# A change to a kernel

A Trainium2 kernel in Tile. Each change is traced through the code before it is run; then its result is given, and at the end why.

## The inputs

From the reference program:

~~~python
D_MODEL = 2048
BATCH = 1
SEQ = 512
DEPTH = 2
D_MIX = D_MODEL
CONV_W = D_MIX // 4
CONV_K = 3
SB_HEADS = 8
SB_HD = 128
SB_W = SB_HEADS * SB_HD
SB_BLOCK = 128
GLA_HEADS = 4
GLA_W = D_MIX - CONV_W - SB_W
GLA_DV = GLA_W // GLA_HEADS
GLA_DK = GLA_DV // 2
GLA_LR = 16
GLA_TAU = 16.0
GLA_CHUNK = 64
EPS = 1e-6
IN_SPLITS = (CONV_W,) * 4 + (SB_W,) * 4 + (GLA_HEADS * GLA_DK,) * 2 + (GLA_W,) * 2 + (GLA_LR,)
N_IN = sum(IN_SPLITS)
kernel_name = "hybrid_conv_stickbreak_gla_parallel"
_drawn_inputs = setup_inputs
def setup_inputs(seed: int = 0) -> dict:
    key = jax.random.key(seed)
    ks = jax.random.split(key, 12)
    f32 = jnp.float32
    n = lambda k, shape: jax.random.normal(k, shape, f32)
    x = n(ks[0], (BATCH, SEQ, D_MODEL))
    norm_g = 1.0 + 0.02 * n(ks[1], (DEPTH, D_MODEL))
    w_in = n(ks[2], (DEPTH, D_MODEL, N_IN)) * D_MODEL ** -0.5
    conv_w = n(ks[3], (DEPTH, CONV_K, CONV_W)) * CONV_K ** -0.5
    conv_b = 0.02 * n(ks[4], (DEPTH, CONV_W))
    sb_qn_g = 1.0 + 0.02 * n(ks[5], (DEPTH, SB_HD))
    sb_kn_g = 1.0 + 0.02 * n(ks[6], (DEPTH, SB_HD))
    gla_w_up = n(ks[7], (DEPTH, GLA_LR, GLA_HEADS * GLA_DK)) * GLA_LR ** -0.5
    gla_b_up = 0.02 * n(ks[8], (DEPTH, GLA_HEADS * GLA_DK))
    gla_on_g = 1.0 + 0.02 * n(ks[9], (DEPTH, GLA_DV))
    w_out = n(ks[10], (DEPTH, D_MIX, D_MODEL)) * (D_MIX ** -0.5) * 0.5
    return {"x": x, "norm_g": norm_g, "w_in": w_in, "conv_w": conv_w, "conv_b": conv_b,
            "sb_qn_g": sb_qn_g, "sb_kn_g": sb_kn_g, "gla_w_up": gla_w_up, "gla_b_up": gla_b_up,
            "gla_on_g": gla_on_g, "w_out": w_out}
def setup_inputs(seed=0):
    import zlib
    import numpy as np
    out = dict(_drawn_inputs(seed))
    spreads = {}
    factors = {'norm_g': 4.135,
     'conv_b': 26.472,
     'sb_qn_g': 35.278,
     'sb_kn_g': 35.661,
     'gla_b_up': 63.602,
     'gla_on_g': 64.0}
    for name, (base, spread) in spreads.items():
        noise = np.random.default_rng([zlib.crc32(name.encode()), seed]).standard_normal(out[name].shape)
        drawn = base * np.exp(spread * noise) if base else spread * noise
        out[name] = __import__('jax').numpy.asarray(drawn.astype(out[name].dtype))
    for name, factor in factors.items():
        out[name] = (out[name] * factor).astype(out[name].dtype)
    return out
~~~

## The kernel

This version passes the check below.

~~~python
import concourse.bass as bass
import concourse.tile as tile
from concourse import bass_isa, mybir
from concourse._compat import with_exitstack
F32 = mybir.dt.float32
F16 = mybir.dt.float16
BF16 = mybir.dt.bfloat16
I32 = mybir.dt.int32
U8 = mybir.dt.uint8
AF = mybir.ActivationFunctionType
ALU = mybir.AluOpType
AX = mybir.AxisListType
LNEXP = "natural_log_exp_and_others"
PSUM = bass.MemoryType.PSUM
DRAM = bass.MemoryType.DRAM
P = 128
EPS = 1e-6
TAU = 16.0
XBITS = 8.0
RED = bass_isa.ReduceOp
CV_H, CV_B, CV_C, CV_G = 0, 512, 1024, 1536
SB_Q, SB_K, SB_V, SB_G = 2048, 3072, 4096, 5120
GL_Q, GL_K, GL_V, GL_G, GL_LR = 6144, 6400, 6656, 7168, 7680
CHUNKS = ((((3, 0), (2, 512)), ((0, 0, 256), (1, 256, 256), (2, 512, 256), (3, 768, 128))),
          (((0, 0), (1, 128)), ((0, 0, 256), (1, 256, 128))))
@with_exitstack
def hybrid_trunk(ctx, tc, x, norm_g, w_in, conv_w, conv_b, sb_qn_g, sb_kn_g,
                 gla_w_up, gla_b_up, gla_on_g, w_out, out):
    nc = tc.nc
    V, S, G, T = nc.vector, nc.scalar, nc.gpsimd, nc.tensor
    depth, D = norm_g.shape
    seq = x.shape[1]
    KT = D // P
    NT = seq // P
    HK = KT // 2
    GW = 256
    LR = 16
    GX = GW + LR
    NG = D // GW
    const = ctx.enter_context(tc.tile_pool(name="const", bufs=1))
    stage = ctx.enter_context(tc.tile_pool(name="stage", bufs=3))
    wpool = ctx.enter_context(tc.tile_pool(name="wpool", bufs=3))
    big = ctx.enter_context(tc.tile_pool(name="big", bufs=4))
    work = ctx.enter_context(tc.tile_pool(name="work", bufs=2))
    small = ctx.enter_context(tc.tile_pool(name="small", bufs=2))
    psp = ctx.enter_context(tc.tile_pool(name="psp", bufs=3, space=PSUM))
    psz = ctx.enter_context(tc.tile_pool(name="psz", bufs=2, space=PSUM))
    psm = ctx.enter_context(tc.tile_pool(name="psm", bufs=1, space=PSUM))
    dram = ctx.enter_context(tc.tile_pool(name="dram", bufs=1, space=DRAM))
    uid = [0]
    def nm(s):
        uid[0] += 1
        return f"{s}_{uid[0]}"
    def sm(n, tag, bufs=None):
        return small.tile([P, n], F32, tag=tag, name=nm(tag), bufs=bufs)
    def wk(shape, tag, bufs=None, dt=F32):
        return work.tile(shape, dt, tag=tag, name=nm(tag), bufs=bufs)
    def newbig(tag, shape, dt):
        return big.tile(shape, dt, tag="big", name=nm(tag))
    def bank(pool, tag):
        return pool.tile([P, 512], F32, tag=tag, name=nm("ps" + tag))
    def bank2():
        return psz.tile([P, 2, 512], F32, tag="z", name=nm("psz"))
    S.preload_act_table_set(LNEXP)
    xin = x.rearrange("b s d -> (b s) d")
    xs = dram.tile([seq, D], F32, tag="xs", name="xs")
    xt = [newbig("x", [P, 2, D], F32) for _ in range(2)]
    def xload(t):
        nc.sync.dma_start(xt[t // 2][:, t % 2, :], xin[t * P:(t + 1) * P, :])
    grow = wk([4, D // 4], "e")
    nc.sync.dma_start(grow, norm_g[0].rearrange("(r c) -> r c", r=4))
    ngr = const.tile([P, depth, KT], F32, tag="ngr", name="ngr")
    S.dma_start(ngr, norm_g.rearrange("l (p k) -> p l k", k=KT))
    xload(0)
    ones = const.tile([P, 1], F32, tag="ones", name="ones")
    V.memset(ones, 1.0)
    epst = const.tile([P, 1], F32, tag="epst", name="epst")
    V.memset(epst, EPS)
    colno = wk([P, P], "gy", 1)
    V.tensor_tensor_scan(colno, ones.to_broadcast([P, P]), ones.to_broadcast([P, P]), -1.0, ALU.mult, ALU.add)
    parno = wk([P, 32], "raw", 1)
    V.transpose(parno, colno[:, :32])
    for q in range(1, 4):
        qs = slice(32 * q, 32 * q + 32)
        V.tensor_scalar(parno[qs], parno[qs], 32.0 * q, None, ALU.add)
    pno = parno[:, :1]
    ident = const.tile([P, P], F32, tag="ident", name="ident")
    V.tensor_scalar(ident, colno, pno, None, ALU.is_equal)
    LEV = [64, 32, 16, 8, 4, 2, 1, 0]
    masks = const.tile([P, len(LEV), P], U8, tag="masks", name="masks")
    def make_masks():
        bits = wk([P, 2, P], "e", dt=I32)
        V.tensor_copy(bits[:, 0, :], colno)
        V.tensor_copy(bits[:, 1, :], pno.to_broadcast([P, P]))
        V.tensor_tensor(bits[:, 0, :], bits[:, 0, :], bits[:, 1, :], ALU.bitwise_xor)
        far = bits[:, 1, :].bitcast(F32)
        V.tensor_copy(far, bits[:, 0, :])
        V.tensor_scalar(bits[:, 1, :], bits[:, 1, :], 0x7F800000, None, ALU.bitwise_and)
        for li, h in enumerate(LEV):
            V.tensor_scalar(masks[:, li, :], far, float(h), None, ALU.is_equal)
    avg = const.tile([P, P], F32, tag="avg", name="avg")
    G.memset(avg, 1.0 / P)
    lrT = const.tile([P, seq], F32, tag="lrT", name="lrT")
    G.memset(lrT, 0.0)
    wup = const.tile([P, depth, 256], F32, tag="wup", name="wup")
    G.memset(wup, 0.0)
    attd = const.tile([P, NT, 2, P], F32, tag="attd", name="attd")
    att16 = [const.tile([P, NT, 2, P], F16, tag=f"att{i}", name=f"att{i}") for i in range(2)]
    HT = P // 2
    src16 = [[const.tile([P, seq], F16, tag=f"src{b}{i}", name=f"src{b}{i}") for i in range(2)] for b in range(2)]
    tgt16 = [[const.tile([P, NT, 2, HT], F16, tag=f"tgt{b}{i}", name=f"tgt{b}{i}") for i in range(2)] for b in range(2)]
    G.memset(attd, 0.0)
    def gains(l):
        gb = [wk([P, D // 2], "g") for _ in range(2)]
        for h in range(2):
            S.dma_start(gb[h], norm_g[l, h * (D // 2):(h + 1) * (D // 2)].partition_broadcast(P))
        return gb
    NP = depth * (12 + 4 + 1 + 1 + 2 + 1)
    prow = wk([NP, P], "e")
    base = {}
    rows = []
    r = 0
    for nm_, ap, n in (
        ("cw", conv_w.rearrange("l j (k c) -> (l j k) c", c=P), depth * 12),
        ("cb", conv_b.rearrange("l (k c) -> (l k) c", c=P), depth * 4),
        ("qn", sb_qn_g, depth),
        ("kn", sb_kn_g, depth),
        ("bu", gla_b_up.rearrange("l (k c) -> (l k) c", c=P), depth * 2),
        ("on", gla_on_g, depth),
    ):
        rows.append((prow[r:r + n, :], ap))
        base[nm_] = r
        r += n
    rows.append((wup[:LR], gla_w_up.rearrange("l r c -> r l c")))
    par = const.tile([P, NP], F32, tag="par", name="par")
    def pcol(k, i):
        return par[:, base[k] + i:base[k] + i + 1]
    def allmax(src, n, tag):
        gm = sm(n, tag + "gm")
        G.partition_all_reduce(gm, src, P, RED.absmax)
        return gm
    def pow2(dst, m, lift, tag):
        c = sm(dst.shape[-1], tag + "pc")
        V.tensor_scalar(c, m, 2.0 ** -90, None, ALU.max)
        V.tensor_scalar(c.bitcast(I32), c.bitcast(I32), 0x7F800000, None, ALU.bitwise_and)
        V.tensor_scalar(dst, c, 2.0 ** lift, None, ALU.mult)
    def rsqrt(dst, src, scale, n, tag):
        r0 = sm(n, tag + "r0")
        S.activation(r0, src, AF.Ln, scale=scale, bias=epst)
        S.activation(r0, r0, AF.Exp, scale=-0.5)
        m = sm(n, tag + "rm")
        V.tensor_scalar(m, src, scale, EPS, ALU.mult, ALU.add)
        t = sm(n, tag + "rt")
        V.scalar_tensor_tensor(t, r0, -0.5, r0, ALU.mult, ALU.mult)
        V.tensor_tensor(t, t, m, ALU.mult)
        V.scalar_tensor_tensor(dst, t, 1.5, r0, ALU.add, ALU.mult)
    xun = const.tile([P, depth], F32, tag="xun", name="xun")
    kg = const.tile([P, depth], F32, tag="kg", name="kg")
    zun = const.tile([P, depth], F32, tag="zun", name="zun")
    nzun = const.tile([P, depth], F32, tag="nzun", name="nzun")
    nbu = const.tile([P, depth, 2], F32, tag="nbu", name="nbu")
    onmax = const.tile([P, depth], F32, tag="onmax", name="onmax")
    gmx = sm(depth, "gmx")
    V.tensor_reduce(gmx, ngr, AX.X, ALU.max, apply_absolute_value=True)
    gps = bank(psm, "m")
    T.transpose(gps[:depth, :P], gmx, ident)
    gtop = sm(depth + 1, "gtop")
    V.tensor_reduce(gtop[:depth, depth:], gps[:depth, :P], AX.X, ALU.max)
    V.tensor_scalar(gtop[:depth, :depth], ident[:depth, :depth], gtop[:depth, depth:], None, ALU.mult)
    T.matmul(gps[:, P:P + depth], ones[:depth].to_broadcast([depth, P]), gtop[:depth, :depth], start=True, stop=True)
    pow2(xun, gps[:, P:P + depth], -XBITS, "x")
    xsc = const.tile([P, depth], F32, tag="xsc", name="xsc")
    V.tensor_scalar(xsc.bitcast(I32), xun.bitcast(I32), -1.0, float(254 << 23), ALU.mult, ALU.add)
    gb = []
    sel = sm(4, "sel")[:4]
    V.tensor_scalar(sel, ident[:4, :4], xsc[:4, 0:1], None, ALU.mult)
    for h in range(2):
        ps = bank2()
        for i in range(2):
            r = 2 * h + i
            T.matmul(ps[:, i, :], sel[:, r:r + 1].to_broadcast([4, P]), grow, start=True, stop=True)
        gb.append(wk([P, D // 2], "g"))
        S.activation(gb[h], ps.rearrange("p a c -> p (a c)"), AF.Copy)
    identb = const.tile([P, P], BF16, tag="identb", name="identb")
    V.tensor_copy(identb, ident)
    negi = wk([P, P], "ga", dt=F16)
    V.tensor_scalar(negi, ident, -1.0, None, ALU.mult)
    cmask = const.tile([P, P], BF16, tag="cmask", name="cmask")
    V.tensor_scalar(cmask, colno, pno, -1e30, ALU.is_ge, ALU.mult)
    make_masks()
    for a in src16[0] + src16[1] + tgt16[0] + tgt16[1]:
        V.memset(a, 0.0)
    def layer_consts():
        pps = bank(psm, "m")
        T.transpose(pps[:, :NP], prow, ident[:NP, :NP])
        V.tensor_copy(par, pps[:, :NP])
        for l in range(depth):
            V.tensor_reduce(onmax[:, l:l + 1], pcol("on", l), AX.X, ALU.max, apply_absolute_value=True)
            V.tensor_scalar(onmax[:, l:l + 1], onmax[:, l:l + 1], float(P) ** 0.5, None, ALU.mult)
            gq = sm(2, "kg")
            V.scalar_tensor_tensor(gq[:, 0:1], pcol("qn", l), float(P) ** -0.5, pcol("kn", l), ALU.mult, ALU.mult)
            V.tensor_scalar(gq[:, 1:2], allmax(gq[:, 0:1], 1, "k"), 2.0 ** -20, None, ALU.max)
            pow2(zun[:, l:l + 1], gq[:, 1:2], -20.0, "k")
            V.tensor_scalar(nzun[:, l:l + 1], zun[:, l:l + 1], -1.0, None, ALU.mult)
            V.reciprocal(gq[:, 1:2], zun[:, l:l + 1])
            V.tensor_scalar(kg[:, l:l + 1], gq[:, 0:1], gq[:, 1:2], 2.0 ** -10, ALU.mult, ALU.mult)
            V.tensor_scalar(nbu[:, l, :], par[:, base["bu"] + 2 * l:base["bu"] + 2 * l + 2], -1.0, None, ALU.mult)
    specs = []
    for l in range(depth):
        for cols in ([(GL_V, GW)], [(GL_V + GW, GW), (GL_LR, LR)], [(GL_Q, GW)], [(GL_K, GW)],
                     [(GL_G, GW)], [(GL_G + GW, GW)]):
            specs.append((l, w_in, cols))
        conv = [[(l, w_in, [(c0 + j * GW, GW)]) for c0 in (CV_H, CV_C, CV_G, CV_B)] for j in range(2)]
        specs += conv[0]
        for j in range(4):
            for c0 in (SB_V, SB_G, SB_Q, SB_K):
                specs.append((l, w_in, [(c0 + j * GW, GW)]))
        specs += conv[1]
        for gi in range(NG):
            specs.append((l, w_out, [(gi * GW, GW)]))
    ratio = {}
    loaded = {}
    cursor = [0]
    def load(i):
        if i < 3:
            load_(i)
        else:
            with tc.high_priority():
                load_(i)
    staged, peak, scales = {}, {}, {}
    def fetch(i):
        l, src, cols = specs[i]
        staged[i] = st = []
        for h in range(2):
            s_ = stage.tile([P, HK, GX], F32, tag="st", name=nm("st"))
            o = 0
            for c0, w in cols:
                nc.sync.dma_start(
                    s_[:, :, o:o + w],
                    src[l, h * HK * P:(h + 1) * HK * P, c0:c0 + w].rearrange("(k p) n -> p k n", p=P))
                o += w
            st.append(s_)
    def wmax(i, h):
        n = sum(c[1] for c in specs[i][2])
        if h == 0:
            peak[i] = sm(2, "wm")
        V.tensor_reduce(peak[i][:, h:h + 1], staged[i][h][:, :, :n], AX.XY, ALU.max, apply_absolute_value=True)
    def wscale(i):
        l, src, cols = specs[i]
        gm = allmax(peak.pop(i), 2, "w")
        m = sm(1, "wq")
        V.tensor_tensor(m, gm[:, 0:1], gm[:, 1:2], ALU.max)
        p2 = sm(1, "wp")
        pow2(p2, m, -14.0, "w")
        sc = sm(1, "ws")
        V.reciprocal(sc, p2)
        u = sm(1, "wu", bufs=6)
        sw = None
        if src is w_out:
            sw = sm(8, "wsr")
            V.tensor_scalar(sw, ratio[l][0], sc, None, ALU.mult)
            V.tensor_tensor(u, p2, ratio[l][1], ALU.mult)
        else:
            V.tensor_tensor(u, p2, xun[:, l:l + 1], ALU.mult)
        loaded[i] = ([], u)
        scales[i] = (sc, sw)
    def wparts(i, h):
        sc, sw = scales[i]
        return [(slice(2 * j, 2 * j + 2), sw[:, h * 4 + j:h * 4 + j + 1]) for j in range(4)] \
            if sw is not None else [(slice(0, HK), sc)]
    def whi(i, h):
        n = sum(c[1] for c in specs[i][2])
        wh = wpool.tile([P, HK, GX], F16, tag="wh", name=nm("wh"))
        wl = wpool.tile([P, HK, GX], F16, tag="wl", name=nm("wl"))
        for ks, s_ in wparts(i, h):
            S.activation(wh[:, ks, :n], staged[i][h][:, ks, :n], AF.Copy, scale=s_)
        loaded[i][0].append((wh, wl))
    def wlo(i, h):
        n = sum(c[1] for c in specs[i][2])
        wh, wl = loaded[i][0][h]
        for ks, s_ in wparts(i, h):
            V.scalar_tensor_tensor(wl[:, ks, :n], staged[i][h][:, ks, :n], s_, wh[:, ks, :n],
                                   ALU.mult, ALU.subtract)
    def load_(i):
        fetch(i)
        for h in range(2):
            wmax(i, h)
        wscale(i)
        for h in range(2):
            whi(i, h)
            wlo(i, h)
    def weights():
        i = cursor[0]
        cursor[0] += 1
        for j in (i, i + 1):
            if j < len(specs) and j not in loaded:
                load(j)
        return loaded.pop(i)
    fetch(0)
    for t in range(1, NT):
        xload(t)
    fetch(1)
    for dst, ap in rows:
        nc.sync.dma_start(dst, ap)
    ssq = sm(NT * NG, "ssq").rearrange("p (t g) -> p t g", g=NG)
    xscale = {}
    def xnorm(l, t):
        tot = ssq[:, t, 0:1]
        if l:
            tot = sm(1, "xtot")
            V.tensor_reduce(tot, ssq[:, t, :], AX.X, ALU.add)
        rstd = sm(1, "xrstd")
        rsqrt(rstd, tot, 1.0 / D, 1, "x")
        if l:
            rs_ = sm(1, "xrs")
            V.tensor_tensor(rs_, rstd, xsc[:, l:l + 1], ALU.mult)
            rstd = rs_
        xscale[t] = rstd
    def xgain(t, h):
        xv = xt[t // 2][:, t % 2, h * (D // 2):(h + 1) * (D // 2)]
        V.scalar_tensor_tensor(xv, xv, xscale[t], gb[h], ALU.mult, ALU.mult)
    xps = {}
    def xhigh(t, h, dst):
        xv = xt[t // 2][:, t % 2, :]
        xps[t, h] = ps = bank2().rearrange("p a (k c) -> p (a k) c", c=P)
        for i in range(HK):
            k = h * HK + i
            T.matmul(ps[:, i, :], xv[:, k * P:(k + 1) * P], ident, start=i % 4 == 0, stop=True, is_transpose=True,
                     skip_group_check=True)
        S.activation(dst[0][:, t, h * HK:(h + 1) * HK, :], ps, AF.Copy)
    def xlow(t, h, dst, on_pe):
        ps = xps.pop((t, h))
        xh, xl = (a[:, t, h * HK:(h + 1) * HK, :] for a in dst)
        if not on_pe:
            V.tensor_tensor(xl, ps, xh, ALU.subtract)
            return
        for i in range(0, HK, 4):
            T.matmul(ps[:, i:i + 4, :], negi, xh[:, i:i + 4, :], start=False, stop=True, skip_group_check=True)
        S.activation(xl, ps, AF.Copy)
    def xprep(l, t, dst):
        xnorm(l, t)
        for h in range(2):
            xgain(t, h)
            xhigh(t, h, dst)
            xlow(t, h, dst, False)
    def halves(tag):
        return [newbig(tag, [P, NT, KT, P], F16) for _ in range(2)]
    mix = halves("x")
    def xsquare(t):
        jk = wk([P, D], "zw", dt=BF16)
        S.activation(jk, xt[t // 2][:, t % 2, :], AF.Square, accum_out=ssq[:, t, 0:1])
        xnorm(0, t)
    with tc.manual_schedule(engines={mybir.EngineType.DVE, mybir.EngineType.Activation}):
        xsquare(0)
        wmax(0, 0)
        xgain(0, 0)
        wmax(0, 1)
        xgain(0, 1)
        wscale(0)
        xhigh(0, 0, mix)
        whi(0, 0)
        xhigh(0, 1, mix)
        whi(0, 1)
        wlo(0, 0)
        xsquare(1)
        xlow(0, 0, mix, True)
        xlow(0, 1, mix, True)
        wlo(0, 1)
        xgain(1, 0)
        xgain(1, 1)
        xhigh(1, 0, mix)
        xhigh(1, 1, mix)
        xsquare(2)
        xlow(1, 0, mix, True)
        xlow(1, 1, mix, True)
        xgain(2, 0)
        xgain(2, 1)
        wmax(1, 0)
        xhigh(2, 0, mix)
        xhigh(2, 1, mix)
        xsquare(3)
        xlow(2, 0, mix, True)
        xlow(2, 1, mix, True)
        wmax(1, 1)
        xgain(3, 0)
        xgain(3, 1)
        wscale(1)
        xhigh(3, 0, mix)
        xhigh(3, 1, mix)
        whi(1, 0)
        xlow(3, 0, mix, True)
        xlow(3, 1, mix, True)
        wlo(1, 0)
        whi(1, 1)
        wlo(1, 1)
    for l in range(depth):
        last = l == depth - 1
        xh, xl = mix
        def project_cols():
            w, u = weights()
            ps = [bank(psp, "p") for _ in range(2)]
            for h in range(2):
                wh, wl = w[h]
                for c, o in enumerate(ps):
                    cs = slice(c * P, (c + 1) * P)
                    for kk in range(HK):
                        k = h * HK + kk
                        st_ = (h == 0 and kk == 0)
                        en = (h == 1 and kk == HK - 1)
                        T.matmul(o, wh[:, kk, cs], xh[:, :, k, :], start=st_, stop=False)
                        T.matmul(o, wh[:, kk, cs], xl[:, :, k, :], start=False, stop=False)
                        T.matmul(o, wl[:, kk, cs], xh[:, :, k, :], start=False, stop=en)
            return ps, u
        def tok_mm(o, ah, al, w, t, k, n, st_, en):
            wh, wl = w[k // HK]
            kk = k % HK
            T.matmul(o, ah[:, t, k, :], wh[:, kk, :n], start=st_, stop=False, skip_group_check=True)
            T.matmul(o, ah[:, t, k, :], wl[:, kk, :n], start=False, stop=False, skip_group_check=True)
            T.matmul(o, al[:, t, k, :], wh[:, kk, :n], start=False, stop=en, skip_group_check=True)
        def project_toks(ah, al, late=()):
            w, u = weights()
            ps = [bank(psp, "p") for _ in range(2)]
            rounds = [[k for k in range(h * HK, (h + 1) * HK) if k not in late] for h in range(2)] + [list(late)]
            lastk = [q for q in rounds if q][-1][-1]
            for ks in rounds:
                for t in range(NT):
                    o = ps[t // 2][:, (t % 2) * GW:(t % 2 + 1) * GW]
                    for k in ks:
                        tok_mm(o, ah, al, w, t, k, GW, k == 0 and t % 2 == 0, k == lastk)
            return ps, u
        def project_by_token(ah, al, n):
            w, u = weights()
            ps = []
            for t in range(NT):
                o = bank(psp, "p")
                for i, (a_, part) in enumerate(((ah, 0), (ah, 1), (al, 0))):
                    for k in range(KT):
                        T.matmul(o[:, :n], a_[:, t, k, :], w[k // HK][part][:, k % HK, :n],
                                 start=i == 0 and k == 0, stop=i == 2 and k == KT - 1)
                ps.append(o)
                yield t, o, u
        def gate(ps, u, mx=None):
            g = wk([P, 2, seq], "g")
            for c in range(2):
                y = wk([P, seq], "gy", 1)
                S.activation(y, ps[c], AF.Copy, scale=u)
                a = wk([P, seq], "ga")
                S.activation(a, y, AF.Abs)
                S.activation(a, a, AF.Exp, scale=-1.0)
                S.activation(a, a, AF.Ln, bias=1.0)
                V.scalar_tensor_tensor(a, y, 0.0, a, ALU.min, ALU.subtract)
                S.activation(a, a, AF.Exp)
                V.tensor_tensor(g[:, c, :], y, a, ALU.mult)
            if mx is not None:
                V.tensor_reduce(mx, g, AX.XY, ALU.max, apply_absolute_value=True)
            return g
        mix = halves("m")
        mh, ml = mix
        pmix = sm(8, "pmix")
        def mixscale(j, m, tag, top=11.0):
            pow2(pmix[:, j:j + 1], m, -top, tag)
            s_ = sm(1, tag + "smix")
            V.reciprocal(s_, pmix[:, j:j + 1])
            return s_
        def mixsplit(k, y, s_, t0=0):
            y3 = y.rearrange("p (t c) -> p t c", c=P)
            ts_ = slice(t0, t0 + y3.shape[1])
            S.activation(mh[:, ts_, k, :], y3, AF.Copy, scale=s_)
            V.scalar_tensor_tensor(ml[:, ts_, k, :], y3, s_, mh[:, ts_, k, :], ALU.mult, ALU.subtract)
        gv = [wk([P, 2, NT, GW], "v", dt=F16) for _ in range(2)]
        gu = sm(2, "gu")
        def split_v(v, t, o):
            S.activation(v[:, 0, t, :], o, AF.Copy, scale=2.0 ** -20)
            V.scalar_tensor_tensor(v[:, 1, t, :], o, 2.0 ** -20, v[:, 0, t, :], ALU.mult, ALU.subtract)
        for t, o, u in project_by_token(xh, xl, GW):
            split_v(gv[0], t, o[:, :GW])
        if l == 0:
            layer_consts()
        V.tensor_scalar(gu[:, 0:1], u, 2.0 ** 41, None, ALU.mult)
        tp = bank(psm, "m")
        for t, o, u in project_by_token(xh, xl, GX):
            split_v(gv[1], t, o[:, :GW])
            lr = sm(LR, "lr")
            V.tensor_scalar(lr, o[:, GW:GX], u, None, ALU.mult)
            T.transpose(tp[:LR, t * P:(t + 1) * P], lr, ident)
        V.tensor_scalar(gu[:, 1:2], u, 2.0 ** 41, None, ALU.mult)
        V.tensor_copy(lrT[:LR, :], tp[:LR, :])
        Pc = wk([P, 2, seq], "raw", 1)
        for p in range(2):
            gp = bank(psm, "m")
            T.matmul(gp, wup[:, l, p * P:(p + 1) * P], lrT, start=True, stop=True)
            bcol = par[:, base["bu"] + 2 * l + p:base["bu"] + 2 * l + p + 1]
            a = wk([P, seq], "ga")
            S.activation(a, gp, AF.Abs, bias=bcol)
            S.activation(a, a, AF.Exp, scale=-1.0)
            S.activation(a, a, AF.Ln, bias=1.0)
            r_ = wk([P, seq], "gy", 1)
            S.activation(r_, gp, AF.Relu, bias=nbu[:, l, p:p + 1], scale=-1.0)
            V.tensor_tensor(a, a, r_, ALU.add)
            for t in range(NT):
                ts_ = slice(t * P, (t + 1) * P)
                V.tensor_tensor_scan(Pc[:, p, ts_], ones.to_broadcast([P, P]), a[:, ts_], 0.0, ALU.mult, ALU.add)
        nT = sm(2 * NT, "nT").rearrange("p (a t) -> p a t", a=2)
        V.tensor_scalar(nT, Pc.rearrange("p a (t c) -> p a t c", c=P)[:, :, :, P - 1], -1.0 / TAU, None, ALU.mult)
        nT01 = sm(2, "nT01")
        V.tensor_tensor(nT01, nT[:, :, 0], nT[:, :, 1], ALU.add)
        qk = []
        qku = []
        for tag in ("qT", "kT"):
            ps, u = project_cols()
            mx = sm(2, tag + "mx")
            for c in range(2):
                V.tensor_reduce(mx[:, c:c + 1], ps[c], AX.X, ALU.max, apply_absolute_value=True)
            gm = allmax(mx, 2, tag)
            m = sm(1, tag + "m")
            V.tensor_tensor(m, gm[:, 0:1], gm[:, 1:2], ALU.max)
            p2 = sm(1, tag + "p2")
            pow2(p2, m, -14.0, tag)
            s_ = sm(1, tag + "s")
            V.reciprocal(s_, p2)
            o = wk([P, 2, seq], tag)
            for c in range(2):
                S.activation(o[:, c, :], ps[c], AF.Copy, scale=s_)
            qk.append(o)
            un = sm(1, tag + "un")
            V.tensor_tensor(un, p2, u, ALU.mult)
            qku.append(un)
        gq, gk = qk
        att_u = sm(1, "attu")
        V.tensor_scalar(att_u, qku[0], qku[1], 0.125, ALU.mult, ALU.mult)
        V.tensor_scalar(gu, gu, att_u, None, ALU.mult)
        gg, gsc = [], []
        for p in range(2):
            ps, u = project_cols()
            gmx = sm(1, "ggm")
            gg.append(gate(ps, u, gmx))
            m = sm(1, "gb")
            V.tensor_tensor(m, gmx, onmax[:, l:l + 1], ALU.mult)
            gsc.append(mixscale(6 + p, m, "g"))
        def split_src(e, dst, b):
            hi, lo = (dst(a) for a in src16[b])
            S.activation(hi, e, AF.Copy)
            V.tensor_tensor(lo, e, hi, ALU.subtract)
        def split_tgt(e, b):
            for hh in range(2):
                hs = slice(hh * HT, (hh + 1) * HT)
                eh = e[hs].rearrange("p (g c) -> p g c", c=HT)
                hi, lo = (a[hs, :, hh, :] for a in tgt16[b])
                S.activation(hi, eh, AF.Copy)
                V.tensor_tensor(lo, eh, hi, ALU.subtract)
        def mm3(o, sb, ss, tb, g0, g1):
            for i, (a, b) in enumerate(((0, 0), (0, 1), (1, 0))):
                T.matmul(o, src16[sb][a][:, ss], tgt16[tb][b][:, g0:g1].rearrange("p g h c -> p (g h c)"),
                         start=i == 0, stop=i == 2)
        tsl = [slice(t * P, (t + 1) * P) for t in range(NT)]
        for p in range(2):
            Pp, q_, k_ = Pc[:, p, :], gq[:, p, :], gk[:, p, :]
            for li, h in enumerate(LEV[:-1]):
                b = li % 2
                e = wk([P, 2, seq // 2], "e")
                def sides(a):
                    a4 = a.rearrange("p (b s j) -> p b s j", s=2, j=h)
                    return a4[:, :, 0, :], a4[:, :, 1, :]
                (P0, P1), (k0, _), (_, q1) = sides(Pp), sides(k_), sides(q_)
                e0, e1 = (e[:, i, :].rearrange("p (b j) -> p b j", j=h) for i in range(2))
                if h > 1:
                    ref = P0[:, :, h - 1:h].to_broadcast([P, seq // (2 * h), h])
                    V.tensor_tensor(e0, P0, ref, ALU.subtract)
                    V.tensor_tensor(e1, ref, P1, ALU.subtract)
                    S.activation(e, e, AF.Exp, scale=1.0 / TAU)
                    V.scalar_tensor_tensor(e0, e0, 1.0, k0, ALU.min, ALU.mult)
                    split_src(e0, lambda a: sides(a)[0], b)
                else:
                    V.tensor_tensor(e1, P0, P1, ALU.subtract)
                    S.activation(e[:, 1, :], e[:, 1, :], AF.Exp, scale=1.0 / TAU)
                    split_src(k_, lambda a: a, b)
                V.scalar_tensor_tensor(e1, e1, 1.0, q1, ALU.min, ALU.mult)
                split_tgt(e[:, 1, :], b)
                aps = bank2()[:, 0, :]
                for t in range(NT):
                    mm3(aps[:, tsl[t]], b, tsl[t], b, t, t + 1)
                V.copy_predicated(
                    attd.rearrange("p t h (b s j) -> p (t h) b s j", s=2, j=h)[:, :, :, 1, :],
                    masks[:, li, :].rearrange("p (o b s j) -> p o b s j", o=1, s=2, j=h)[:, :, :, 1, :].to_broadcast(
                        [P, 2 * NT, HT // h, h]),
                    aps.rearrange("p (t b j) -> p t b j", t=2 * NT, j=h))
            aps = bank2()
            for b in range(2):
                split_tgt(q_[:, b * 256:(b + 1) * 256], b)
                for t in range(2):
                    mm3(aps[:, b, t * 256:(t + 1) * 256], 0, tsl[2 * b + t], b, 2 * t, 2 * t + 2)
            for t in range(NT):
                V.copy_predicated(attd[:, t].rearrange("p h (g c) -> p g h c", g=2),
                                  masks[:, len(LEV) - 1, :].rearrange("p (g o c) -> p g o c", o=1, g=2).to_broadcast(
                                      [P, 2, 2, HT]),
                                  aps[:, t // 2, (t % 2) * 256:(t % 2 + 1) * 256].rearrange(
                                      "p (g h c) -> p g h c", g=2, h=2))
            for two, bias in ((0, (nT[:, p, 0:1], None, nT[:, p, 2:3], None)),
                              (1, (nT01[:, p:p + 1], nT[:, p, 1:2], None, nT[:, p, 2:3]))):
                e = wk([P, 2, 256], "e")
                n = [0, 0]
                for t in range(NT):
                    tgt = int(t >= 2 if two else t % 2)
                    et = e[:, tgt, n[tgt] * P:(n[tgt] + 1) * P]
                    n[tgt] += 1
                    S.activation(et, Pp[:, tsl[t]], AF.Exp, scale=(-1.0 if tgt else 1.0) / TAU,
                                 bias=bias[t] if bias[t] is not None else 0.0)
                    V.scalar_tensor_tensor(et, et, 1.0, (q_ if tgt else k_)[:, tsl[t]], ALU.min, ALU.mult)
                split_src(e[:, 0, :], lambda a: a[:, :256], two)
                split_tgt(e[:, 1, :], two)
            for i in range(NT):
                S.activation(att16[0][:, i], attd[:, i], AF.Copy, scale=2.0 ** -21)
                V.scalar_tensor_tensor(att16[1][:, i], attd[:, i], 2.0 ** -21, att16[0][:, i], ALU.mult, ALU.subtract)
            ax = [wk([P, 2, 512], tag, dt=F16) for tag in ("za", "za", "e")]
            aps = bank2()
            mm3(aps[:, 0, :256], 0, tsl[0], 0, 0, 2)
            mm3(aps[:, 0, 256:], 0, tsl[1], 0, 2, 4)
            mm3(aps[:, 1, :], 1, tsl[0], 1, 0, 4)
            aps2 = bank2()
            mm3(aps2[:, 0, :], 1, tsl[1], 1, 0, 4)
            for a, o in zip(ax, (aps[:, 0], aps[:, 1], aps2[:, 0])):
                S.activation(a[:, 0], o, AF.Copy, scale=2.0 ** -21)
                V.scalar_tensor_tensor(a[:, 1], o, 2.0 ** -21, a[:, 0], ALU.mult, ALU.subtract)
            ops2 = bank2()
            for hh in range(2):
                ops_ = ops2[:, hh, :]
                seqmm = [(tsl[t], t, [a[:, t, hh, :] for a in att16]) for t in range(NT)]
                for t, cs, a, g0, g1 in ((0, tsl[1], ax[0], 0, 2), (2, tsl[3], ax[0], 2, 4),
                                         (0, slice(256, 512), ax[1], 0, 4), (1, slice(256, 512), ax[2], 0, 4)):
                    seqmm.append((cs, t, [a[:, i].rearrange("p (g h c) -> p g h c", h=2, c=HT)[:, g0:g1, hh, :]
                                          for i in range(2)]))
                for i, (cs, t, a) in enumerate(seqmm):
                    for n, (vi, ai) in enumerate(((0, 0), (0, 1), (1, 0))):
                        T.matmul(ops_[:, cs], gv[p][:, vi, t, hh * P:(hh + 1) * P], a[ai], start=i == n == 0,
                                 stop=i == len(seqmm) - 1 and n == 2, skip_group_check=True)
            for hh in range(2):
                ops_ = ops2[:, hh, :]
                o_ = wk([P, seq], "za")
                V.tensor_scalar(o_, ops_, gu[:, p:p + 1], None, ALU.mult)
                sq = wk([P, seq], "e")
                S.activation(sq, o_, AF.Square)
                ms = bank(psm, "m")
                T.matmul(ms, avg, sq, start=True, stop=True)
                r_ = wk([P, seq], "e")
                S.activation(r_, ms, AF.Ln, bias=epst)
                S.activation(r_, r_, AF.Exp, scale=-0.5)
                V.tensor_tensor(sq, r_, r_, ALU.mult)
                V.scalar_tensor_tensor(sq, ms, EPS, sq, ALU.add, ALU.mult)
                V.tensor_scalar(sq, sq, -0.5, 1.5, ALU.mult, ALU.add)
                V.tensor_tensor(r_, r_, sq, ALU.mult)
                V.tensor_tensor(o_, o_, r_, ALU.mult)
                V.scalar_tensor_tensor(o_, o_, pcol("on", l), gg[p][:, hh, :], ALU.mult, ALU.mult)
                mixsplit(12 + 2 * p + hh, o_, gsc[p])
        def weight_ratio():
            pmx = allmax(pmix, 8, "r")
            V.tensor_reduce(pmx[:, 0:1], pmx, AX.X, ALU.max)
            pmx = pmx[:, 0:1]
            rp = sm(1, "rpm")
            V.reciprocal(rp, pmx)
            rt_ = sm(8, "ratio")
            V.tensor_scalar(rt_, pmix, rp, None, ALU.mult)
            ratio[l] = (rt_, pmx)
        def conv_in(j):
            ps, u = project_cols()
            hb = wk([P, 2, seq], "qT")
            for c in range(2):
                S.activation(hb[:, c, :], ps[c], AF.Copy, scale=u)
            ps, u = project_cols()
            uc = wk([P, 2, seq], "raw", 1) if j else wk([P, 2, seq], "zw")
            for c in range(2):
                V.scalar_tensor_tensor(uc[:, c, :], ps[c], u, hb[:, c, :], ALU.mult, ALU.mult)
            y = wk([P, 2, seq], "kT")
            for c in range(2):
                ch = 2 * j + c
                def w_(i):
                    return pcol("cw", (l * 3 + i) * 4 + ch)
                V.tensor_scalar(y[:, c, :], uc[:, c, :], w_(2), pcol("cb", l * 4 + ch), ALU.mult, ALU.add)
                for d in (1, 2):
                    V.scalar_tensor_tensor(y[:, c, d:], uc[:, c, :seq - d], w_(2 - d), y[:, c, d:], ALU.mult, ALU.add)
            return y
        def conv_out(j, y):
            ps, u = project_cols()
            g = gate(ps, u)
            V.tensor_tensor(y, y, g, ALU.mult)
            bound = sm(2, "cm")
            def limit(m):
                V.tensor_reduce(m, y, AX.XY, ALU.max, apply_absolute_value=True)
                return m
            if j:
                V.tensor_scalar(bound[:, 1:2], limit(bound[:, 0:1]), loaded[cursor[0]][1], 2.0 ** 35, ALU.mult, ALU.mult)
                s_ = mixscale(j, bound[:, 1:2], "c", 14.0)
                weight_ratio()
            ps, u = project_cols()
            for c in range(2):
                V.scalar_tensor_tensor(y[:, c, :], ps[c], u, y[:, c, :], ALU.mult, ALU.mult)
            if not j:
                s_ = mixscale(j, limit(bound[:, 0:1]), "c")
            for c in range(2):
                mixsplit(2 * j + c, y[:, c, :], s_)
        conv_out(0, conv_in(0))
        for j in range(4):
            bm = sm(2, "bm")
            ps, u = project_toks(xh, xl)
            vhl = wk([P, 2, NT, GW], "v", dt=F16)
            vh, vl = vhl[:, 0], vhl[:, 1]
            for b in range(2):
                bs = slice(2 * b, 2 * b + 2)
                v3 = ps[b].rearrange("p (a c) -> p a c", a=2)
                S.activation(vh[:, bs, :], v3, AF.Copy, scale=2.0 ** -20)
                V.scalar_tensor_tensor(vl[:, bs, :], v3, 2.0 ** -20, vh[:, bs, :], ALU.mult, ALU.subtract)
            V.tensor_reduce(bm[:, 0:1], vh, AX.XY, ALU.max, apply_absolute_value=True)
            vu = sm(2, "vu")
            V.tensor_scalar(vu[:, 0:1], u, 2.0 ** 20, None, ALU.mult)
            V.tensor_scalar(vu[:, 1:2], u, 2.0 ** 6, None, ALU.mult)
            ps, u = project_cols()
            g = gate(ps, u, bm[:, 1:2])
            gm = allmax(bm[:, 0:1], 1, "b")
            m = sm(1, "sbm")
            V.scalar_tensor_tensor(m, gm, vu[:, 0:1], bm[:, 1:2], ALU.mult, ALU.mult)
            s_ = mixscale(2 + j, m, "b")
            qkT = []
            for tag, gain in (("qT", 2.0 ** 10), ("kT", kg[:, l:l + 1])):
                ps, u = project_toks(xh, xl)
                sq = sm(8, "qs")
                for t in range(NT):
                    for hh in range(2):
                        jk = wk([P, P], "jk", 1, dt=BF16)
                        o = (t % 2) * GW + hh * P
                        S.activation(jk, ps[t // 2][:, o:o + P], AF.Square, accum_out=sq[:, 2 * t + hh:2 * t + hh + 1])
                u2 = sm(1, "qu2")
                V.tensor_scalar(u2, u, u, 1.0 / P, ALU.mult, ALU.mult)
                rs = sm(8, "qr")
                rsqrt(rs, sq, u2, 8, "q")
                V.tensor_scalar(rs, rs, u, None, ALU.mult)
                raw = wk([P, NT, GW], "raw", 1)
                for b in range(2):
                    V.tensor_tensor(raw[:, 2 * b:2 * b + 2, :].rearrange("p a (h c) -> p (a h) c", c=P),
                                    ps[b].rearrange("p (a c) -> p a c", c=P),
                                    rs[:, 4 * b:4 * b + 4].rearrange("p (a o) -> p a o", o=1).to_broadcast([P, 4, P]),
                                    ALU.mult)
                nT_ = wk([P, 2, 2, seq], tag, dt=F16)
                tp = bank2()
                for hh in range(2):
                    for t in range(NT):
                        T.transpose(tp[:, hh, t * P:(t + 1) * P], raw[:, t, hh * P:(hh + 1) * P], ident)
                S.activation(nT_[:, 0], tp, AF.Copy, scale=gain)
                V.scalar_tensor_tensor(nT_[:, 1], tp, gain, nT_[:, 0], ALU.mult, ALU.subtract)
                qkT.append(nT_)
            qT, kT = qkT
            for hh in range(2):
                for qtiles, regs in CHUNKS:
                    q0 = min(t for t, _ in qtiles)
                    zw = sum(n for _, _, n in regs)
                    z = bank2().rearrange("p a c -> p (a c)")
                    for t, o in qtiles:
                        for i, (a_, b_) in enumerate(((0, 0), (0, 1), (1, 0))):
                            T.matmul(z[:, o:o + (t + 1) * P], qT[:, a_, hh, tsl[t]], kT[:, b_, hh, :(t + 1) * P],
                                     start=i == 0 and o % 512 == 0, stop=False, skip_group_check=True)
                        T.matmul(z[:, o + t * P:o + (t + 1) * P], identb, cmask, start=False, stop=True,
                                 skip_group_check=True)
                    a = wk([P, zw], "za")
                    zs = zun[:, l:l + 1]
                    S.activation(a, z[:, :zw], AF.Abs, scale=zs)
                    S.activation(a, a, AF.Exp, scale=-1.0)
                    S.activation(a, a, AF.Ln, bias=1.0)
                    w = wk([P, zw], "zw")
                    S.activation(w, z[:, :zw], AF.Relu, scale=nzun[:, l:l + 1])
                    V.scalar_tensor_tensor(w, w, -1.0, a, ALU.mult, ALU.subtract)
                    V.scalar_tensor_tensor(a, z[:, :zw], zs, w, ALU.mult, ALU.subtract)
                    for t, o in qtiles:
                        back = a[:, o:o + (t + 1) * P][:, ::-1]
                        V.tensor_tensor_scan(back, ones.to_broadcast([P, (t + 1) * P]), back, 0.0,
                                             ALU.mult, ALU.add)
                    V.tensor_tensor(w[:, :zw - 1], w[:, :zw - 1], a[:, 1:], ALU.subtract)
                    S.activation(w, w, AF.Exp)
                    wT = bank2().rearrange("p a c -> p (a c)")
                    for kt, ko, n in regs:
                        for t, o in qtiles:
                            if t >= kt:
                                c0 = ko + n - (q0 + 2 - t) * P
                                T.transpose(wT[:, c0:c0 + P], w[:, o + kt * P:o + (kt + 1) * P], ident)
                    wh, wl = (wk([P, zw], "w" + c, 1, F16) for c in "hl")
                    S.activation(wh, wT[:, :zw], AF.Copy, scale=2.0 ** 14)
                    V.scalar_tensor_tensor(wl, wT[:, :zw], 2.0 ** 14, wh, ALU.mult, ALU.subtract)
                    op = bank(psm, "m")[:, :2 * P]
                    hs = slice(hh * P, (hh + 1) * P)
                    for i, (kt, ko, n) in enumerate(regs):
                        for a_, b_ in ((vh, wh), (vh, wl), (vl, wh)):
                            T.matmul(op[:, 2 * P - n:], a_[:, kt, hs], b_[:, ko:ko + n], start=i == 0 and b_ is wh and a_ is vh,
                                     stop=i == len(regs) - 1 and a_ is vl, skip_group_check=True)
                    y = wk([P, 2 * P], "e")
                    V.scalar_tensor_tensor(y, op, vu[:, 1:2], g[:, hh, q0 * P:(q0 + 2) * P], ALU.mult, ALU.mult)
                    mixsplit(4 + 2 * j + hh, y, s_, q0)
        conv_out(1, conv_in(1))
        if not last:
            xt = [newbig("x", [P, 2, D], F32) for _ in range(2)]
            ssq = sm(NT * NG, "ssq").rearrange("p (t g) -> p t g", g=NG)
            gb = gains(l + 1)
        res_src = xin if l == 0 else xs
        def finish(gi, t, n, ps, u, rt, ot):
            cs = slice(gi * GW, (gi + 1) * GW)
            dst = ot[:, t:t + n, :] if last else xt[t // 2][:, t % 2:t % 2 + n, cs]
            V.scalar_tensor_tensor(dst, ps.rearrange("p (a c) -> p a c", c=GW)[:, :n, :], u, rt[:, t:t + n, :],
                                   ALU.mult, ALU.add)
            to = out[0] if last else xs
            nc.sync.dma_start(to[t * P:(t + n) * P, cs].rearrange("(t p) c -> p t c", p=P), dst)
            if not last:
                for i in range(n):
                    jk = wk([P, GW], "xjk", 1, dt=BF16)
                    S.activation(jk, dst[:, i, :], AF.Square, accum_out=ssq[:, t + i, gi:gi + 1])
        for gi in range(NG):
            rt = wk([P, NT, GW], "qT")
            S.dma_start(rt, res_src[:, gi * GW:(gi + 1) * GW].rearrange("(t p) c -> p t c", p=P))
            ot = wk([P, NT, GW], "kT") if last else None
            if gi == NG - 1:
                for t, o, u in project_by_token(mh, ml, GW):
                    finish(gi, t, 1, o[:, :GW], u, rt, ot)
                    if not last:
                        with tc.high_priority():
                            xprep(l + 1, t, mix)
            else:
                ps, u = project_toks(mh, ml, (2, 3) if gi < 2 else ())
                for b in range(2):
                    finish(gi, 2 * b, 2, ps[b], u, rt, ot)
_INS = ["x", "norm_g", "w_in", "conv_w", "conv_b", "sb_qn_g", "sb_kn_g",
        "gla_w_up", "gla_b_up", "gla_on_g", "w_out"]
_OUTS = [((1, 512, 2048), "float32")]
def kernel(**inputs):
    import numpy as _np
    import concourse.bacc as _bacc
    import concourse.tile as _tile
    from concourse import mybir as _mybir
    from concourse.bass_utils import run_bass_kernel_spmd as _run
    nc = _bacc.Bacc("TRN2", target_bir_lowering=False, num_devices=1)
    arrays, args = {}, []
    for name in _INS:
        a = _np.ascontiguousarray(inputs[name])
        arrays[f"in_{name}_dram"] = a
        args.append(nc.dram_tensor(f"in_{name}_dram", a.shape, _mybir.dt.from_np(a.dtype), kind="ExternalInput").ap())
    for i, (shape, dtype) in enumerate(_OUTS):
        dt = _mybir.dt.from_np(_np.dtype(dtype))
        args.append(nc.dram_tensor(f"out_{i}_dram", shape, dt, kind="ExternalOutput").ap())
    with _tile.TileContext(nc, schedule_with_timeline_sim=True) as tc:
        hybrid_trunk(tc, *args)
    r = _run(nc, [arrays], core_ids=[0])
    got = tuple(r.results[0][f"out_{i}_dram"] for i in range(len(_OUTS)))
    return got[0]
~~~

## The check

Each version is built for the chip and then run in the instruction-level simulator with its race detector on. The run must end, and the outputs must be finite and agree with the reference within bounds. A version can fail by a data race, a semaphore race, a deadlock, NaN or inf, wrong values, a read of memory that it has not written, or a refusal by the build. The simulator fills memory that was never written with NaN and refuses most reads of bytes that still belong to an earlier tile. Tile gives a tile its slot at its first write; tiles of one tag take their slots in the order in which the code first writes them, while other ready work may be reordered; a deadlock over slots is found when the kernel is built.

## Change 1, to the kernel above

~~~diff
--- before.py
+++ after.py
@@ -72,6 +72,8 @@
     ngr = const.tile([P, depth, KT], F32, tag="ngr", name="ngr")
     S.dma_start(ngr, norm_g.rearrange("l (p k) -> p l k", k=KT))
     xload(0)
+    order = tc.manual_schedule(engines={mybir.EngineType.DVE, mybir.EngineType.Activation})
+    order.__enter__()
     ones = const.tile([P, 1], F32, tag="ones", name="ones")
     V.memset(ones, 1.0)
     epst = const.tile([P, 1], F32, tag="epst", name="epst")
@@ -174,7 +176,7 @@
     gb = []
     sel = sm(4, "sel")[:4]
     V.tensor_scalar(sel, ident[:4, :4], xsc[:4, 0:1], None, ALU.mult)
-    for h in range(2):
+    def spread(h):
         ps = bank2()
         for i in range(2):
             r = 2 * h + i
@@ -187,9 +189,6 @@
     V.tensor_scalar(negi, ident, -1.0, None, ALU.mult)
     cmask = const.tile([P, P], BF16, tag="cmask", name="cmask")
     V.tensor_scalar(cmask, colno, pno, -1e30, ALU.is_ge, ALU.mult)
-    make_masks()
-    for a in src16[0] + src16[1] + tgt16[0] + tgt16[1]:
-        V.memset(a, 0.0)
     def layer_consts():
         pps = bank(psm, "m")
         T.transpose(pps[:, :NP], prow, ident[:NP, :NP])
@@ -350,49 +349,54 @@
         jk = wk([P, D], "zw", dt=BF16)
         S.activation(jk, xt[t // 2][:, t % 2, :], AF.Square, accum_out=ssq[:, t, 0:1])
         xnorm(0, t)
-    with tc.manual_schedule(engines={mybir.EngineType.DVE, mybir.EngineType.Activation}):
-        xsquare(0)
-        wmax(0, 0)
-        xgain(0, 0)
-        wmax(0, 1)
-        xgain(0, 1)
-        wscale(0)
-        xhigh(0, 0, mix)
-        whi(0, 0)
-        xhigh(0, 1, mix)
-        whi(0, 1)
-        wlo(0, 0)
-        xsquare(1)
-        xlow(0, 0, mix, True)
-        xlow(0, 1, mix, True)
-        wlo(0, 1)
-        xgain(1, 0)
-        xgain(1, 1)
-        xhigh(1, 0, mix)
-        xhigh(1, 1, mix)
-        xsquare(2)
-        xlow(1, 0, mix, True)
-        xlow(1, 1, mix, True)
-        xgain(2, 0)
-        xgain(2, 1)
-        wmax(1, 0)
-        xhigh(2, 0, mix)
-        xhigh(2, 1, mix)
-        xsquare(3)
-        xlow(2, 0, mix, True)
-        xlow(2, 1, mix, True)
-        wmax(1, 1)
-        xgain(3, 0)
-        xgain(3, 1)
-        wscale(1)
-        xhigh(3, 0, mix)
-        xhigh(3, 1, mix)
-        whi(1, 0)
-        xlow(3, 0, mix, True)
-        xlow(3, 1, mix, True)
-        wlo(1, 0)
-        whi(1, 1)
-        wlo(1, 1)
+    xsquare(0)
+    wmax(0, 0)
+    spread(0)
+    xgain(0, 0)
+    wmax(0, 1)
+    spread(1)
+    xgain(0, 1)
+    wscale(0)
+    xhigh(0, 0, mix)
+    xsquare(1)
+    whi(0, 0)
+    xgain(1, 0)
+    xgain(1, 1)
+    xhigh(0, 1, mix)
+    whi(0, 1)
+    wlo(0, 0)
+    wlo(0, 1)
+    xlow(0, 0, mix, True)
+    xlow(0, 1, mix, True)
+    xhigh(1, 0, mix)
+    xhigh(1, 1, mix)
+    xsquare(2)
+    xlow(1, 0, mix, True)
+    xlow(1, 1, mix, True)
+    xsquare(3)
+    xgain(2, 0)
+    xgain(2, 1)
+    wmax(1, 0)
+    xhigh(2, 0, mix)
+    xhigh(2, 1, mix)
+    xgain(3, 0)
+    xgain(3, 1)
+    wmax(1, 1)
+    wscale(1)
+    xlow(2, 0, mix, True)
+    xlow(2, 1, mix, True)
+    whi(1, 0)
+    xhigh(3, 0, mix)
+    xhigh(3, 1, mix)
+    wlo(1, 0)
+    whi(1, 1)
+    xlow(3, 0, mix, True)
+    xlow(3, 1, mix, True)
+    wlo(1, 1)
+    make_masks()
+    for a in src16[0] + src16[1] + tgt16[0] + tgt16[1]:
+        V.memset(a, 0.0)
+    order.__exit__(None, None, None)
     for l in range(depth):
         last = l == depth - 1
         xh, xl = mix
@@ -433,7 +437,7 @@
             ps = []
             for t in range(NT):
                 o = bank(psp, "p")
-                for i, (a_, part) in enumerate(((ah, 0), (ah, 1), (al, 0))):
+                for i, (a_, part) in enumerate(((ah, 0), (al, 0), (ah, 1))):
                     for k in range(KT):
                         T.matmul(o[:, :n], a_[:, t, k, :], w[k // HK][part][:, k % HK, :n],
                                  start=i == 0 and k == 0, stop=i == 2 and k == KT - 1)
~~~

### Trace

1. The diff, hunk by hunk.
   - Hunk 1: `order = tc.manual_schedule(engines={DVE, Activation})` is entered before `ones` is written, so DVE and Activation setup work falls inside it.
   - Hunk 2: the loop that fills `gb` becomes `spread(h)`. It uses a `z` PSUM tile, `sel`, `grow` (tag `e`) and a `g` tile.
   - Hunk 3: `make_masks()` and the memsets of `src16`/`tgt16` leave this place.
   - Hunk 4: the prologue calls are reordered, with `spread` calls added. The masks and memsets move to the end, before `order.__exit__`. Tags touched include `z`, `wh`, `wl`, `st`, `xrstd`, `e`, `gy`.
   - Hunk 5: the operand passes in `project_by_token` become (ah,0), (al,0), (ah,1).

2. Hunk 2: who writes `gb[h]` before it is read? `spread(0)` appends `gb[0]` and writes it by `S.activation(gb[h], ...)`, and `xgain(0, 0)` comes later. `spread(1)` stands before `xgain(0, 1)`. Python resolves `gb` through the closure, and the later `gb = gains(l + 1)` rebinds the same cell only after these calls. `r` and `ps` are locals of `spread`. The names are sound.

3. Tag `e` (2 slots). First writes now run `grow`, `prow` (the rows DMA), then `bits` in `make_masks`. `bits` is the third and takes the slot of `grow`, whose last readers are the matmuls in `spread(1)`, far earlier. The next `e` tiles come in the GLA loop, after `layer_consts` has read `prow` and after the masks are made. That closes. Tag `gy` has one slot, held by `colno` until `make_masks`; its next writer is `r_`, after the second projection. `pno` sits in the single `raw` slot, likewise needed next by `Pc`. Neither is requested by the first projection.

4. Tag `z` (2 slots of two banks). Order: spread 0, spread 1, x(0,0), x(0,1), x(1,0), x(1,1), x(2,0), x(2,1), x(3,0), x(3,1). Each spread tile is read by its Activation copy at once. `xlow(0, 0)` and `xlow(0, 1)` precede `xhigh(1, 0)`; both tile-1 lows precede `xhigh(2, 0)`; both tile-2 lows precede `xhigh(3, 0)`. At most two are outstanding, so no request precedes its release in the list.

5. Tags `xrstd` and `st`. `xsquare(2)` follows the two gains of token tile 1, so its `xrstd` takes tile 0's slot. `xsquare(3)` takes tile 1's, and tile 2 stays live until `xgain(2, 1)`. With three `st` slots, the fourth stage half (1,1) takes the slot of (0,0), free after `wlo(0, 0)`; `wmax(1, 1)` reads it later. Both close.

6. Tag `wh`: `wpool` has `bufs=3`. The prologue writes four `wh` tiles: `whi(0, 0)` slot 0, `whi(0, 1)` slot 1, `whi(1, 0)` slot 2, and `whi(1, 1)`, which needs slot 0 back. Who releases slot 0? `wh(0,0)` is read by `wlo(0, 0)` and by the first `project_by_token(xh, xl, GW)` through `w[k // HK][part]` for k = 0 to 7, for t = 0, 1, 2 and 3. The release waits for all accessors, so the matmuls of t = 3 are included.

7. What do the t = 3 matmuls need? Pass (al,0) reads `a_[:, 3, k, :]` of `xl` for k = 0 to 7 against `wh(0,0)`. Those bytes are written by `xlow(3, 0, mix, True)`, whose last line is `S.activation(xl, ps, AF.Copy)` on Activation. In the new list the tail is `whi(1, 1)`, `xlow(3, 0, ...)`, `xlow(3, 1, ...)`, `wlo(1, 1)`. `whi(1, 1)` is also `S.activation(wh[...])`, on the same engine and inside the same region. In the old list both `xlow(3, ...)` calls stood before `whi(1, 1)`.

8. Is the region's order binding? `manual_schedule` with these engines holds DVE and Activation instructions of the region to written order. Then `whi(1, 1)` waits for slot 0; slot 0 waits for the t = 3 `al` matmul; that waits for `xl` of t = 3; and its writer is queued behind `whi(1, 1)`. The cycle has no exit within those lines.

9. Would the old list already hang by the same reasoning? There, t = 3 needs a fourth `p` bank from a pool of three, so `split_v` for t = 0 must run on Activation although it is written after `whi(1, 1)`. It is outside the region and can be placed ahead of a blocked `whi(1, 1)`; that accounts for the passing version. `xlow(3, 0)` in the new version is inside the region, so that escape is not available to it.

10. Does hunk 5 loosen the cycle? It permutes three passes. `wh(0,0)` is read with `al` in pass two instead of three, and the t = 3 read remains in either order. `start` stays with i = 0 and `stop` with i = 2, so each accumulation group is still properly opened and ended. It neither helps nor harms.

11. `wl` also has three slots. `wlo(1, 1)` is its fourth write and waits on `wl(0,0)`, read by the first projection. It follows `xlow(3, 1)`, so it alone makes no cycle. The masks and memsets behind it on DVE are needed only by the GLA stage, which follows the second projection. These close.

12. Weighing: names, `z` banks, `st` and `e` slots hold. The fault is the position of `whi(1, 1)` before `xlow(3, 0)`, with only three `wh` slots. If the region's order binds, the cycle exists on every schedule and should be met while slots are assigned, before any value is computed. The remaining doubt is whether the region lets a blocked member be passed. The forecast is a deadlock found at the build.

Verdict before the run: it deadlocks (chance of passing: 10 in 100).

### Result

The version deadlocked.

~~~text
DeadlockException: Deadlock detected!
Tile wh_72_388 (needed by I-390, InstActivation from kernel.py::275) is waiting for a slot of tag 'wh' of pool 'wpool' (bufs=3); all of that tag's slots are held by wh_42_242, wh_45_257, wh_68_364.
Tile st_123_943 (needed by I-944, InstDMACopy from kernel.py::237) is waiting for a slot of tag 'st' of pool 'stage' (bufs=3); all of that tag's slots are held by st_16_167, st_93_666, st_94_668.
Tile psp_110_802 (needed by I-803, InstMatmult from kernel.py::442) is waiting for a slot of tag 'p' of pool 'psp' (bufs=3); all of that tag's slots are held by psp_106_694, psp_108_748, psp_84_580.
If the tiles on a line above must be live at the same time, raise bufs= for their tag or give some of them another tag.
  line 847, in kernel: with _tile.TileContext(nc, schedule_with_timeline_sim=True) as tc:
~~~

## Trying a fix

Step 8 found it: wh_72_388 is the tile of `whi(1, 1)`, and wh_42_242 is that of `whi(0, 0)`, held for psp_84_580, the bank of t = 3. Both `xlow(3, ...)` calls must precede `whi(1, 1)`; moving that call keeps the new interleaving otherwise.

~~~diff
--- before.py
+++ after.py
@@ -390,7 +390,7 @@
     xhigh(3, 1, mix)
     wlo(1, 0)
-    whi(1, 1)
     xlow(3, 0, mix, True)
     xlow(3, 1, mix, True)
+    whi(1, 1)
     wlo(1, 1)
     make_masks()
~~~

Both `xl` halves of t = 3 are now written before `whi(1, 1)` waits, so the first projection can finish and release the first `wh` slot. Its `split_v` calls stand outside the region, as in the passing kernel. The remaining risk is the masks and memsets behind `wlo(1, 1)` on DVE: they hold the `gy` and `raw` slots longer, yet the first projection needs neither. No tile or byte is added, so a pass is likely. Chance of passing: 88 in 100.

The patched version passed the check.

The run confirms that moving `whi(1, 1)` behind the `xlow(3, ...)` calls cures the fault for the check; the patched version was not run on a chip. Its place ahead of them is given up. "Both `xlow(3, ...)` calls must precede" claims too much: `wh` of `whi(0, 0)` meets only k = 0 to 7, written by `xlow(3, 0, mix, True)`. A fourth `wh` slot would be another place only if SBUF had room for it, untested.

## Why change 1 failed

A slot returns only after its last reader, and where no other slot of the tag can come free, that reader must not depend on work ordered behind the request. The rule comes from steps 6 to 8 and from the wait for a `wh` slot in the message. Before the change, both `xlow(3, ...)` calls stood ahead of `whi(1, 1)`, so each input of the last reader was written without waiting for the request.

On a chip. The build stops while the instructions are being ordered, so no program exists and nothing reaches a chip.

The trace in hindsight. Steps 6 to 8 decided it. Step 8 took it as given that `manual_schedule` keeps Activation in written order, which the printed lines do not define; the deadlock and the pass after moving one line support it. The `p` line bears out step 9's mechanism: psp_84_580 (t = 3 of the first projection), psp_106_694 and psp_108_748 (t = 0 and 1 of the second) hold all three slots, so the banks of t = 0, 1 and 2 of the first projection were already released and their `split_v` calls were placed ahead of the waiting `whi(1, 1)`. The trace did not foresee the `st` and `p` lines of the message, which are likely consequences of the same stop. The swapped pass order in `project_by_token` stands in the patched version, as step 10 held, though no run tested that hunk alone.

To carry over. When reordering calls inside a fixed-order engine region, take each request beyond a tag's slot count, find the last reader of the slot it needs, and check that this reader is not itself ordered behind the request in that region and does not depend, through its inputs, the slot of its output or other instructions, on work that is.
